# A change to a kernel

A Trainium2 kernel in raw Bass. Each change is traced through the code before it is run; then its result is given, and at the end why.

## The inputs

From the reference program:

~~~python
D_MODEL = 2048
BATCH = 1
SEQ = 128
DEPTH = 2
DEC_BATCH = 1
DEC_SEQ = 128
PAST_LEN = 128
GRID_W = 64
D_MIX = D_MODEL
HEAD_DIM = 128
N_HEADS = (D_MIX // 2) // HEAD_DIM
N_KV_HEADS = 2
GROUP = N_HEADS // N_KV_HEADS
D_ATTN = N_HEADS * HEAD_DIM
D_KV = N_KV_HEADS * HEAD_DIM
ROPE_THETA = 10000.0
Q_BLOCK = 128
D_CONV = D_MIX // 4
CONV_WIDTH = 3
D_RWKV = D_MIX // 4
RWKV_HEAD = 64
RWKV_HEADS = D_RWKV // RWKV_HEAD
DECAY_RANK = 32
A_RANK = 32
GATE_RANK = 96
D_RWKV_IN = 3 * D_RWKV + DECAY_RANK + A_RANK + GATE_RANK
D_IN = D_ATTN + 2 * D_KV + 3 * D_CONV + D_RWKV_IN
SPLIT_IN = [D_ATTN, D_ATTN + D_KV, D_ATTN + 2 * D_KV, D_ATTN + 2 * D_KV + D_CONV,
            D_ATTN + 2 * D_KV + 2 * D_CONV, D_ATTN + 2 * D_KV + 3 * D_CONV]
SPLIT_RWKV = [D_RWKV, 2 * D_RWKV, 3 * D_RWKV, 3 * D_RWKV + DECAY_RANK,
              3 * D_RWKV + DECAY_RANK + A_RANK]
D_FF = -(-(8 * D_MODEL) // (3 * 256)) * 256
N_MOD = 6
EPS = 1e-6
GN_EPS = 64e-5
def setup_inputs(seed: int = 0) -> dict:
    key = jax.random.key(seed)
    ks = jax.random.split(key, 32)
    def nrm(i, shape, scale):
        return jax.random.normal(ks[i], shape, jnp.float32) * scale
    L, D = DEPTH, D_MODEL
    return {
        'x_prompt': nrm(0, (BATCH, SEQ, D), 1.0),
        'x_sample': nrm(1, (DEC_BATCH, DEC_SEQ, D), 1.0),
        'cache_k': nrm(2, (DEC_BATCH, L, PAST_LEN, N_KV_HEADS, HEAD_DIM), 1.0),
        'cache_v': nrm(3, (DEC_BATCH, L, PAST_LEN, N_KV_HEADS, HEAD_DIM), 1.0),
        'state_rwkv': nrm(4, (DEC_BATCH, L, 2, RWKV_HEADS, RWKV_HEAD, RWKV_HEAD), 0.1),
        'c': nrm(5, (DEC_BATCH, D), 1.0),
        'c_ctx': nrm(6, (D,), 1.0),
        'w_ada': nrm(7, (L, D, N_MOD * D), D ** -0.5),
        'b_ada': nrm(8, (L, N_MOD * D), 0.01),
        'norm_g': 1.0 + nrm(9, (L, 4, D), 0.05),
        'w_in': nrm(10, (L, D, D_IN), D ** -0.5),
        'q_norm': 1.0 + nrm(11, (L, HEAD_DIM), 0.05),
        'k_norm': 1.0 + nrm(12, (L, HEAD_DIM), 0.05),
        'conv_w': nrm(13, (L, CONV_WIDTH, D_CONV), CONV_WIDTH ** -0.5),
        'rwkv_mu': 0.5 + nrm(14, (L, D_RWKV_IN), 0.1),
        'rwkv_w0': nrm(15, (L, 2, D_RWKV), 1.0),
        'rwkv_w_up': nrm(16, (L, 2, DECAY_RANK, D_RWKV), 0.1),
        'rwkv_a0': nrm(17, (L, 2, D_RWKV), 0.1),
        'rwkv_a_up': nrm(18, (L, 2, A_RANK, D_RWKV), 0.1),
        'rwkv_g_up': nrm(19, (L, GATE_RANK, D_RWKV), GATE_RANK ** -0.5),
        'rwkv_k_k': 0.85 + nrm(20, (L, D_RWKV), 0.02),
        'rwkv_k_a': 1.0 + nrm(21, (L, D_RWKV), 0.02),
        'rwkv_r_k': nrm(22, (L, RWKV_HEADS, RWKV_HEAD), 0.1),
        'rwkv_ln_g': 1.0 + nrm(23, (L, D_RWKV), 0.05),
        'rwkv_ln_b': nrm(24, (L, D_RWKV), 0.01),
        'w_out': nrm(25, (L, D_MIX, D), D_MIX ** -0.5),
        'w_gate': nrm(26, (L, D, D_FF), D ** -0.5),
        'w_up': nrm(27, (L, D, D_FF), D ** -0.5),
        'w_down': nrm(28, (L, D_FF, D), D_FF ** -0.5),
    }
def setup_inputs(seed=0):
    import zlib
    import numpy as np
    out = dict(_drawn_inputs(seed))
    spreads = {}
    factors = {'state_rwkv': 8.0, 'q_norm': 8.0, 'rwkv_ln_g': 6.694, 'rwkv_ln_b': 54.455}
    for name, (base, spread) in spreads.items():
        noise = np.random.default_rng([zlib.crc32(name.encode()), seed]).standard_normal(out[name].shape)
        drawn = base * np.exp(spread * noise) if base else spread * noise
        out[name] = __import__('jax').numpy.asarray(drawn.astype(out[name].dtype))
    for name, factor in factors.items():
        out[name] = (out[name] * factor).astype(out[name].dtype)
    return out
~~~

## The kernel

This version passes the check below. Parts that the changes do not touch are left out, as marked.

~~~python
from contextlib import ExitStack
import numpy as np
import concourse.bass as bass
from concourse import mybir
F32 = mybir.dt.float32
F32R = mybir.dt.float32r
U32 = mybir.dt.uint32
ALU = mybir.AluOpType
ACT = mybir.ActivationFunctionType
AX = mybir.AxisListType.X
P = 128
LAYERS = 2
D = 2048
KT = D // P
NW = 512
# ... lines 16 to 20 left out
D_RW = 512
RW_HEADS, RH = 8, 64
FT = D_RW // P
OFF_CONV = D_ATT
OFF_RW = OFF_CONV + 3 * D_CONV
RANK, GATE_RANK = 32, 96
D_RWIN = 3 * D_RW + 2 * RANK + GATE_RANK
# ... lines 28 to 33 left out
LEVELS = 6
CPT = KT // 2
LEAD = 4
SLOTS = 2 * LEAD
WIN_TILES = -(-D_IN // NW)
WIN_LAST = D_IN - (WIN_TILES - 1) * NW
OUT_TILES = D // NW
FF_TILES = D_FF // NW
# ... lines 42 to 44 left out
Q_WOUT = Q_ADA2 + 16 * 2
Q_FFN = Q_WOUT + OUT_TILES * 2
Q_LAYER = Q_FFN + FF_TILES * 6
ADA_EARLY = 8
FFN_CHUNKS = 3 * CPT
C_ID, C_BO, C_BM, C_LV = 0, 128, 256, 384
C_I2 = C_LV + LEVELS * HALF
# ... lines 52 to 58 left out
COL_MU, COL_W0, COL_A0, COL_KK, COL_KA, COL_RK, COL_LG, COL_LB, COL_CV = 0, 14, 22, 30, 34, 38, 42, 46, 50
ROWS_P = 62
COL_NG = ROWS_P
# ... lines 62 to 68 stand in the diff
def constants():
    c = np.zeros((P, C_ALL), np.float32)
    i = np.arange(P)
# ... lines 72 to 75 left out
    for n in range(LEVELS):
# ... lines 77 to 97 left out
def hybrid_trunk(nc, A, O):
    ctx = ExitStack()
    with ctx:
        def sb(name, shape, dt=F32, at=ctx):
            return at.enter_context(nc.sbuf_tensor(name, shape, dt))
        def sem(name):
            return ctx.enter_context(nc.semaphore(name))
# ... lines 105 to 117 left out
        wg = sb("wg", [GATE_RANK, D_RW])
# ... lines 119 to 121 left out
        s0all = sb("s0all", [P, 2, FT, RH])
# ... lines 123 to 128 left out
        bank = [ctx.enter_context(nc.psum_tensor(f"bank{i}", [P, NW], F32)) for i in range(8)]
# ... lines 130 to 147 left out
        with ExitStack() as ph:
            uT = sb("uT", [P, 14, 2, 130], F32, ph)
            with ExitStack() as ph2:
# ... lines 151 to 156 left out
                xg = sb("xg", [GATE_RANK, 2, P], F32, ph2)
                wS = sb("wS", [64, 2, P], F32, ph2)
                gS = sb("gS", [GATE_RANK, P], F32, ph2)
# ... lines 160 to 177 left out
        with ExitStack() as ph:
            o = sb("o", [P, 2, D], F32, ph)
            with ExitStack() as ph2:
                xs = sb("xs", [P, 2, D], F32, ph2)
                tf = sb("tf", [P, 2, NW], F32, ph2)
# ... lines 183 to 201 left out
        passed = sem("passed")
        con_in, c_in, x_in = sem("con_in"), sem("c_in"), sem("x_in")
        cs_done = sem("cs_done")
        raw_full = [sem(f"raw_full{n}") for n in range(SLOTS)]
        hi_ready, lo_ready = sem("hi_ready"), sem("lo_ready")
        chunk_used = sem("chunk_used")
        rows_out, ada_post = sem("rows_out"), sem("ada_post")
        evac_v, evac_s = sem("evac_v"), sem("evac_s")
        par_rows, par_tabs = sem("par_rows"), sem("par_tabs")
        prm_zero, cols_T = sem("prm_zero"), sem("cols_T")
        end_pe, end_act, end_dve, end_pool = sem("end_pe"), sem("end_act"), sem("end_dve"), sem("end_pool")
        vsteps, fsteps = sem("vsteps"), sem("fsteps")
        sq_in, ms_in, rs_in, xs_in = sem("sq_in"), sem("ms_in"), sem("rs_in"), sem("xs_in")
        nt_T, nt_f, nt_hi, nt_lo = sem("nt_T"), sem("nt_f"), sem("nt_hi"), sem("nt_lo")
        nt_m, nt_fa = sem("nt_m"), sem("nt_fa")
        rg_m, rg_T = sem("rg_m"), sem("rg_T")
        rr_v, rp_T = sem("rr_v"), sem("rp_T")
        ac_v, rw_S1, rw_S1s, rw_W2, rw_R2 = (sem(n) for n in ("ac_v", "rw_S1", "rw_S1s", "rw_W2", "rw_R2"))
        cv_T, cv_ch, cv_z, cv_m, cv_out = sem("cv_T"), sem("cv_ch"), sem("cv_z"), sem("cv_m"), sem("cv_out")
        at_ms, at_rs, at_qk, at_T = sem("at_ms"), sem("at_rs"), sem("at_qk"), sem("at_T")
# ... lines 222 to 227 stand in the diff
        rw_stage, rw_lr, rw_sig, rw_aa = sem("rw_stage"), sem("rw_lr"), sem("rw_sig"), sem("rw_aa")
        rw_s0, rw_VS, rw_Vt, rw_c, rw_E = sem("rw_s0"), sem("rw_VS"), sem("rw_Vt"), sem("rw_c"), sem("rw_E")
        rw_kr, rw_A, rw_m, rw_S0s = sem("rw_kr"), sem("rw_A"), sem("rw_m"), sem("rw_S0s")
        rw_bo, rw_bon, rw_bg, rw_bgT, rw_bgs = sem("rw_bo"), sem("rw_bon"), sem("rw_bg"), sem("rw_bgT"), sem("rw_bgs")
        rw_mA = sem("rw_mA")
        rw_bv, rw_lo = sem("rw_bv"), sem("rw_lo")
        rw_R, rw_Rs, rw_SA, rw_SAs = sem("rw_R"), sem("rw_Rs"), sem("rw_SA"), sem("rw_SAs")
        lv_X0, lv_C, lv_U, lv_Us, lv_XM, lv_X = (sem(n) for n in ("lv_X0", "lv_C", "lv_U", "lv_Us", "lv_XM", "lv_X"))
        rw_Y, rw_ST, rw_y, rw_mean, rw_yc, rw_y2 = (sem(n) for n in ("rw_Y", "rw_ST", "rw_y", "rw_mean", "rw_yc", "rw_y2"))
        rw_var, rw_vs, rw_vr, rw_o, rw_hi = (sem(n) for n in ("rw_var", "rw_vs", "rw_vr", "rw_o", "rw_hi"))
        ST_v, st_out, y_out = sem("ST_v"), sem("st_out"), sem("y_out")
        ff_s, ff_g, ff_u, ff_T, ff_hi, ff_lo, dn_out = (sem(n) for n in (
# ... lines 240 to 243 left out
        def ffn_base(l, j):
            return l * Q_LAYER + Q_FFN - 2 + 6 * j + (2 * min(j - 1, ADA_EARLY) if l + 1 < LAYERS else 0)
# ... lines 246 to 251 left out
        def settle(eng):
            eng.sem_inc(passed, 1)
        def phase_end(eng, who, l, k):
            settle(eng)
            eng.drain().then_inc(ENDS[who], 1)
            for name, s in ENDS.items():
                if name != who:
                    eng.wait_ge(s, l * BARS + k + 1)
            settle(eng)
# ... lines 261 to 283 left out
        def _(sp):
# ... lines 285 to 289 left out
            def load(q, c, src, width=NW):
                sp.wait_ge(chunk_used, q * 4 + (c + 1))
                sp.dma_start(rawW[:, c % SLOTS, :, 0:width], src).then_inc(raw_full[c % SLOTS], 16)
            def load_tile(q, w, n0, width=NW):
                for c in range(CPT):
                    load(q, c, w[:, 2 * c:2 * c + 2, bass.ds(n0, width)], width)
# ... lines 296 to 299 left out
            for l in range(LAYERS):
                wada, win, wout, wgate, wup, wdown = (A[n][l].rearrange("(k p) n -> p k n", p=P) for n in (
                    "w_ada", "w_in", "w_out", "w_gate", "w_up", "w_down"))
                ql = l * Q_LAYER
# ... lines 304 to 336 left out
        def _(act):
            def hi(q, c0, c1, width=NW):
                for c in range(c0, c1):
                    act.wait_ge(raw_full[c % SLOTS], q * 8 + 16 * (c // SLOTS + 1))
                    act.wait_ge(chunk_used, q * 4 + (c + 1 + SLOTS - LEAD))
                    act.activation(hiW[:, c % LEAD, :, 0:width], rawW[:, c % SLOTS, :, 0:width],
                                   ACT.Copy).then_inc(hi_ready, 1)
            def tile_done(q):
                act.wait_ge(chunk_used, q * 4 + (CPT + SLOTS))
            def evac(q, out, b, width=NW):
                tile_done(q)
                act.activation(out, bank[b][:, 0:width], ACT.Copy).then_inc(evac_s, 1)
            def squares(xs, src):
                for g in range(2):
                    act.activation(xs[:, g], src[:, g], ACT.Square, accum_out=ss[:, g:g + 1]).then_inc(sq_in, 1)
            def norm(it, tf, sh):
                act.wait_ge(nt_m, it + 1)
                for b in range(8):
                    g, kq = b % 2, b // 2
                    if g == 0:
                        act.wait_ge(nt_T, it * 8 + (b + 2))
                        if kq:
                            act.wait_ge(nt_lo, it * 8 + b)
                        for j in range(4):
                            k = 4 * kq + j
                            e = act.activation(tf[:, 1, j * P:(j + 1) * P], bank[5 + b % 4][:, j * P:(j + 1) * P], ACT.Identity,
                                               bias=modT[:, sh, k, 1:2], scale=modT[:, sh + 1, k, 1:2])
                        e.then_inc(nt_fa, 1)
                        act.wait_ge(nt_f, it * 4 + (kq + 1))
                    else:
                        act.wait_ge(nt_fa, it * 4 + (kq + 1))
                    act.activation(actH[:, 4 * kq:4 * kq + 4, g * P:(g + 1) * P],
                                   tf[:, b % 2].rearrange("p (k t) -> p k t", k=4), ACT.Copy).then_inc(nt_hi, 1)
# ... lines 370 to 400 left out
            def win(l, i0, i1):
                qw, sw = l * Q_LAYER + Q_WIN, l * (WIN_TILES + OUT_TILES)
                for i in range(i0, i1):
                    t = i // CPT
                    width = WIN_LAST if t == WIN_TILES - 1 else NW
                    act.wait_ge(raw_full[i % SLOTS], qw * 8 + 16 * (t + 1))
                    act.wait_ge(chunk_used, qw * 4 + (i + 1 + SLOTS - LEAD))
                    act.activation(hiW[:, i % LEAD, :, 0:width], rawW[:, i % SLOTS, :, 0:width],
                                   ACT.Copy).then_inc(hi_ready, 1)
                    if i >= CPT + LEAD - 1 and i % CPT == LEAD - 1:
                        win_out(l, t - 1)
            def win_out(l, t):
                n0, width = t * NW, WIN_LAST if t == WIN_TILES - 1 else NW
                act.wait_ge(chunk_used, (l * Q_LAYER + Q_WIN) * 4 + (t * CPT + CPT + SLOTS))
                act.activation(proj[:, 1, n0:n0 + width], bank[(1, 3)[t % 2]][:, 0:width], ACT.Copy).then_inc(evac_s, 1)
            def heads_in(l, g):
# ... lines 417 to 424 left out
                act.activation(qT[:, 0:4], bank[4][:].rearrange("p (h t) -> p h t", h=4), ACT.Copy).then_inc(at_ca, 1)
                act.wait_ge(at_T, it * 3 + 3)
                act.activation(kT[:, :, 0:nk].rearrange("p v (s t) -> p s v t", t=P),
                               bank[6][:, 0:2 * nk].rearrange("p (s v t) -> p s v t", v=2, t=P), ACT.Copy).then_inc(at_ca, 1)
# ... lines 429 to 437 left out
            def probs(l, g):
                it = l * 2 + g
                act.wait_ge(at_PT, it * 2 + 1)
                for k in range(g + 1):
                    e = act.activation(pT[:, k, 0:4], bank[4 + 2 * k][:].rearrange("p (h t) -> p h t", h=4), ACT.Copy)
                e.then_inc(at_pa, 1)
            def heads_out(l, g):
                act.wait_ge(at_O, (l * 2 + g) * 2 + 1)
                act.activation(mixF[:, 0:4, g * P:(g + 1) * P], bank[6][:].rearrange("p (h t) -> p h t", h=4),
                               ACT.Copy).then_inc(at_oa, 1)
            def conv(l):
                for g in range(2):
                    act.wait_ge(cv_T, l * 6 + (g + 1))
                    act.activation(chT[:, g], bank[4 + g][:].rearrange("p (f t) -> p f t", f=4), ACT.Copy).then_inc(cv_ch, 1)
            def turn_u(l, b):
                act.wait_ge(u_T, l * 7 + (2 * b + 1))
                act.activation(uT[:, 4 * b:4 * b + 4, 0, 1:129], bank[(6, 4)[b % 2]][:].rearrange("p (f t) -> p f t", f=4),
                               ACT.Copy).then_inc(u_a, 1)
            def turn_low(l):
# ... lines 457 to 468 stand in the diff
                    act.activation(gS[:], wg[:, bass.ds(f * P, P)], ACT.Copy).then_inc(rw_stage, 1)
                    act.wait_ge(rw_lo, it + 1)
# ... lines 471 to 482 left out
                    act.activation(Vt[:], bank[3][:, 0:256].rearrange("p (g c) -> p g c", g=2), ACT.Copy).then_inc(rw_Vt, 1)
# ... lines 484 to 491 left out
                    act.activation(actH[:, part], mixF[:, part], ACT.Copy).then_inc(mix_hi, 1)
                    act.wait_ge(rw_R, it + 1)
                    act.activation(Rs, bank[6][:].rearrange("p (n i) -> p n i", n=4), ACT.Copy).then_inc(rw_Rs, 1)
                    def levels(n, q, first=False):
                        for w in range(2):
                            for d in range(2):
                                if w or not first:
                                    act.wait_ge(lv_U, n + (2 * w + d + 3))
                                    act.activation(U[:, d], bank[d][:, 0:4 * HALF].rearrange("p (s t) -> p s t", s=4),
                                                   ACT.Copy).then_inc(lv_Us, 1)
                            if w == 0 and first:
                                act.wait_ge(rw_bgT, it + 1)
# ... lines 504 to 510 stand in the diff
                        for d in range(2):
                            hs = halves[d][half]
                            e = act.activation(SA[hs, 2 * d:2 * d + 2], bank[7][hs, 2 * d * P:(2 * d + 2) * P].rearrange(
                                "p (n i) -> p n i", n=2), ACT.Copy, scale=-1.0)
                        e.then_inc(said, 1)
                    act.wait_ge(rw_ST, it + 1)
                    act.activation(STs[:], bank[1][:, 0:2 * RH].rearrange("p (d j) -> p d j", d=2), ACT.Copy).then_inc(ST_v, 1)
                    act.wait_ge(ST_v, it + 1)
# ... lines 519 to 524 stand in the diff
                    act.activation(yy[3], yy[2], ACT.Sqrt).then_inc(rw_vr, 1)
                    act.wait_ge(rw_o, it + 1)
                    act.activation(actH[:, bass.ds(f + 12, 1), :], yy[0].unsqueeze(1), ACT.Copy).then_inc(rw_hi, 1)
                    act.wait_ge(st_out, it * 32 + 32)
                    settle(act)
            def ffn(l):
                ql = l * Q_LAYER
                def gate(q, j):
                    tile_done(q)
                    for g in range(2):
                        act.activation(sg[:, g], bank[g][:], ACT.Sigmoid).then_inc(ff_s, 1)
                def turned(j):
                    for g in range(2):
                        act.wait_ge(ff_T, l * (2 * FF_TILES) + j * 2 + (g + 1))
                        act.activation(ffH[:, :, g * P:(g + 1) * P],
                                       bank[4 + g][:].rearrange("p (k t) -> p k t", k=4), ACT.Copy).then_inc(ff_hi, 1)
                def high(j, i0, i1):
                    for i in range(i0, i1):
                        at = place(l, j, i)
                        before = place(l, j, i - LEAD) if i >= LEAD else place(l, j - 1, i + FFN_CHUNKS - LEAD) if j > 1 else at - LEAD
                        act.wait_ge(raw_full[at % SLOTS], 16 * (at // SLOTS + 1))
                        act.wait_ge(chunk_used, before + 1 + SLOTS)
                        act.activation(hiW[:, i % LEAD], rawW[:, at % SLOTS], ACT.Copy).then_inc(hi_ready, 1)
                hi(ql + Q_FFN, 4, 12)
                gate(ql + Q_FFN, 0)
                hi(ql + Q_FFN + 2, 4, 12 if not ada_in(l, 1) else 8)
                if l + 1 < LAYERS:
                    high(1, 0, 4)
                    for j in range(1, FF_TILES):
                        high(j, 4, 12)
                        act.wait_ge(ff_u, l * FF_TILES + j)
                        act.wait_ge(chunk_used, place(l, j, CPT - 1) + 1 + SLOTS)
                        for g in range(2):
                            act.activation(sg[:, g], bank[g][:], ACT.Sigmoid).then_inc(ff_s, 1)
                        turned(j - 1)
                        high(j, 12, 16)
                        if 2 <= j < 7:
                            parameters(l + 1, j - 2)
                        high(j, 16, 28)
                else:
                    with act.Fori(1, FF_TILES) as j:
                        qb = act.snap(ql + (Q_FFN - 2) + j * 6)
                        hi(qb, 4, 12)
                        act.wait_ge(ff_u, l * FF_TILES + j)
                        gate(qb, j)
                        turned(j - 1)
                        hi(qb + 2, 4, 12)
                        hi(qb + 4, 4, 12)
                turned(FF_TILES - 1)
                hi(ffn_base(l, FF_TILES - 1) + 6, 4, 8)
# ... lines 575 to 578 left out
            act.activation(csv, bank[0][:, 0:2 * KT].rearrange("p (g k) -> p g k", g=2), ACT.Copy).then_inc(cs_done, 1)
            act.wait_ge(x_in, 32)
            for l in range(LAYERS):
                ql = kept(act, l * Q_LAYER)
                squares(xs, x)
# ... lines 584 to 586 left out
                phase_end(act, "act", l, 0)
                win(l, 0, 4)
                norm(l * 2, tf, 0)
# ... lines 590 to 612 left out
                turn_u(l, 1)
                win(l, 68, 76)
                turn_u(l, 2)
# ... lines 616 to 640 stand in the diff
        @block.gpsimd
        def _(pool):
            def power(out, in_):
                n = in_.shape[1]
                return pool.tensor_tensor(out, in_, mhalf.to_broadcast([P, n]), ALU.pow)
            def stats(n, l):
                pool.wait_ge(ms_in, l * 4 + (n + 1))
                power(rstd, ms).then_inc(rs_in, 1)
            pool.wait_ge(con_in, 16)
            pool.memset(s0bd[:], 0.0).then_inc(rw_s0, 1)
            for l in range(LAYERS):
                pool.wait_ge(sq_in, l * 8 + 2)
                settle(pool)
                pool.tensor_scalar(ms, ss, 1.0 / D, EPS, ALU.mult, ALU.add).then_inc(ms_in, 1)
                stats(0, l)
                pool.wait_ge(rs_in, l * 4 + 1)
                settle(pool)
                for g in range(2):
                    pool.tensor_scalar(xs[:, g], x[:, g], rstd[:, g:g + 1], None, ALU.mult).then_inc(xs_in, 1)
                phase_end(pool, "pool", l, 0)
                pool.wait_ge(at_ms, l + 1)
                power(qst[:, 104:124], qst[:, 84:104]).then_inc(at_rs, 1)
                pool.wait_ge(at_PT, l * 4 + 4)
                settle(pool)
                pool.memset(mT[:], 0.0).then_inc(cv_z, 1)
# ... lines 666 to 678 stand in the diff
                        e = pool.tensor_copy(s0bd[hs, :, hs], s0all[hs, :, bass.ds(f, 1), :].rearrange("p d f j -> p (d f) j"))
                    e.then_inc(rw_s0, 1)
                    pool.wait_ge(rw_s0, it + 2)
                    unit = con[:, C_I2:C_I2 + HALF].unsqueeze(1).broadcast_to([P, 4, HALF])
                    pool.wait_ge(rw_v, it + 1)
                    settle(pool)
                    for d in range(2):
                        pool.tensor_copy(X[:, d, :, 0:HALF], unit)
                    for d in range(2):
                        pool.wait_ge(rw_mA, it * 2 + (d + 1))
                        for k, hs in enumerate(halves[0]):
                            settle(pool)
                            pool.tensor_copy(AC[hs, d], AE[hs, d, :, hs]).then_inc(ac_v, 1)
                            pool.wait_ge(ac_v, it * 4 + (2 * d + k + 1))
                    settle(pool)
# ... lines 694 to 697 left out
                    pool.wait_ge(lv_C, it * (2 * LEVELS) + 2)
                    settle(pool)
                    for d in range(2):
                        e = pool.tensor_tensor(X[:, d, :, HALF:P], CT[:, d], unit, ALU.add)
# ... lines 702 to 708 stand in the diff
                            settle(pool)
                            pool.tensor_tensor(CT[:, d], AC[:, d],
                                               con[:, bass.ds(v * HALF + C_LV, HALF)].unsqueeze(1).broadcast_to([P, 4, HALF]),
# ... lines 712 to 732 stand in the diff
                    for n in range(2):
                        k = 2 * c + n
                        for g in range(2):
                            out = bank[banks[g]][:, 0:width]
                            Hk, Lk = actH[:, k, g * P:(g + 1) * P], actL[:, k, g * P:(g + 1) * P]
                            mm(out, Hk, hiW[:, c % LEAD, n, 0:width], k == 0, False)
                            mm(out, Hk, loW[:, c % SLOTS, n, 0:width], False, False)
                            e = mm(out, Lk, hiW[:, c % LEAD, n, 0:width], False, k == KT - 1)
                    e.then_inc(chunk_used, 1)
# ... lines 742 to 744 left out
            def ada_chunks(q, c0, c1, b, k0=None):
                for c in range(c0, c1):
                    pe.wait_ge(raw_full[c % SLOTS], q * 8 + 16 * (c // SLOTS + 1))
                    for n in range(2):
                        k = 2 * c + n if k0 is None else k0 + 2 * (c - c0) + n
# ... lines 750 to 756 left out
            def ada(q, a):
                for t in range(2):
                    pe.wait_ge(rows_out, a + (t + 1))
                    ada_chunks(q + 2 * t, 0, CPT, 2 * t)
# ... lines 761 to 771 left out
            def norm(it, xs):
                for b in range(8):
                    g, kq = b % 2, b // 2
                    if b < 2:
                        pe.wait_ge(xs_in, it * 2 + (g + 1))
                    if b >= 4:
                        pe.wait_ge((nt_f, nt_fa)[g], it * 4 + (kq - 1))
                    for j in range(4):
                        e = pe.transpose(bank[4 + b % 4][:, j * P:(j + 1) * P], xs[:, g, (4 * kq + j) * P:(4 * kq + j + 1) * P], ident)
                    e.then_inc(nt_T, 1)
            def win(l, i0, i1):
                sl = l * S_LAYER
                for i in range(i0, i1):
                    t, c = i // CPT, i % CPT
                    width = WIN_LAST if t == WIN_TILES - 1 else NW
# ... lines 787 to 790 left out
                    pe.wait_ge(lo_ready, sl * 4 + (i + 1))
                    for n in range(2):
                        k = 2 * c + n
                        for g in range(2):
                            out = bank[2 * (t % 2) + g][:, 0:width]
                            Hk, Lk = actH[:, k, g * P:(g + 1) * P], actL[:, k, g * P:(g + 1) * P]
                            mm(out, Hk, hiW[:, i % LEAD, n, 0:width], k == 0, False)
                            mm(out, Hk, loW[:, i % SLOTS, n, 0:width], False, False)
                            e = mm(out, Lk, hiW[:, i % LEAD, n, 0:width], False, k == KT - 1)
# ... lines 800 to 864 left out
            def turn_u(l, b):
                evacuated(l, 6 + b)
                for g in range(2):
# ... lines 868 to 871 left out
                    else:
                        pe.wait_ge((u_a, u_v)[g], l * 3 + 1)
# ... lines 874 to 876 left out
                    e.then_inc(u_T, 1)
            def turn_low(l):
                evacuated(l, 9)
                pe.wait_ge(u_a, l * 3 + 2)
                settle(pe)
                for g in range(2):
                    c = OFF_RW + 12 * P
                    pe.transpose(bank[4][0:64, g * P:(g + 1) * P], proj[:, g, c:c + 64], ident)
# ... lines 885 to 898 stand in the diff
                    mm(bank[6][:, 0:256], gS[:], flat(xg[:])).then_inc(rw_lr, 1)
                    pe.wait_ge(rw_sq, it + 1)
# ... lines 901 to 911 left out
                    for d in range(2):
# ... lines 913 to 916 left out
                        for m, left in enumerate((be, ga)):
                            if d == 1 and m == 1:
                                pe.wait_ge(rw_mA, it * 2 + 1)
                                settle(pe)
# ... lines 921 to 940 left out
                    settle(pe)
                    def levels(n, m, v, first=False):
                        for w in range(2):
                            for d in range(2):
                                pe.wait_ge(lv_C, n + (2 * w + d + 1))
                                pe.wait_ge(lv_X, n + (2 * w + d + 1))
                                settle(pe)
# ... lines 948 to 953 left out
                            for d in range(2):
# ... lines 955 to 957 left out
                                settle(pe)
# ... lines 959 to 979 left out
                    pe.wait_ge(lv_X, it * (2 * LEVELS) + (2 * LEVELS + 2))
# ... lines 981 to 1029 left out
            def ffn(l):
                sl = l * S_LAYER
# ... lines 1032 to 1057 left out
                def block_with_ada(j):
                    for i in range(FFN_CHUNKS):
# ... lines 1060 to 1074 left out
                        pe.wait_ge(lo_ready, (sl + S_FFN - 2 + 6 * j) * 4 + (i + 1))
                        for m in range(2):
                            for g in range(2):
                                if i < 2 * CPT:
                                    k, H, L, b, last = 2 * (i % CPT) + m, actH, actL, 2 * (i // CPT), KT - 1
                                else:
                                    k, H, L, b, last = 2 * (i % 2) + m, ffH, ffL, (0, 4)[((i - 2 * CPT) // 2) % 2], 3
# ... lines 1082 to 1088 left out
                        if i == 2 * CPT - 1 and ada_in(l, j - 1):
                            turn_rows(rows1[:, 0], 7).then_inc(ada_post, 1)
                gemm(sl + S_FFN, (0, 1), normed=l * 16 + 8)
                gemm(sl + (S_FFN + 2), (2, 3))
# ... lines 1093 to 1095 left out
                else:
                    with pe.Fori(1, FF_TILES) as j:
                        sb_ = pe.snap(sl + (S_FFN - 2) + j * 6)
                        pe.wait_ge(ff_g, l * FF_TILES + j)
                        pe.wait_ge(dn_out, l * (4 * FF_TILES) + j * 4 - 1)
                        gemm(sb_, (0, 1))
                        pe.wait_ge(dn_out, l * (4 * FF_TILES) + j * 4)
                        turn(j - 1)
                        gemm(sb_ + 2, (2, 3))
# ... lines 1105 to 1107 left out
                down(sl + (S_FFN + 4 + 6 * (FF_TILES - 1)), FF_TILES - 1)
# ... lines 1109 to 1114 left out
            for l in range(LAYERS):
                ql = kept(pe, l * Q_LAYER)
                if l == 0:
                    with pe.Fori(0, 4) as i:
                        ada(kept(pe, ql + Q_ADA01 + i * 4), kept(pe, l * 8 + i * 2))
                pe.wait_ge(par_rows, l * (13 * 16) + 13 * 16)
                settle(pe)
# ... lines 1122 to 1124 left out
                phase_end(pe, "pe", l, 0)
                norm(l * 2, xs)
                sl = kept(pe, l * S_LAYER)
# ... lines 1128 to 1149 left out
                win(l, 58, 66)
                turn_u(l, 1)
                win(l, 66, 74)
# ... lines 1153 to 1172 stand in the diff
            R = Steps(dve, fsteps, FSTEPS)
            TT, TS, STT = dve.tensor_tensor, dve.tensor_scalar, dve.scalar_tensor_tensor
            def lo(s, c0, c1, width=NW):
                for c in range(c0, c1):
                    dve.wait_ge(hi_ready, s * 4 + (c + 1))
                    slot = c % SLOTS
                    TT(loW[:, slot, :, 0:width], rawW[:, slot, :, 0:width], hiW[:, c % LEAD, :, 0:width].bitcast(F32),
                       ALU.subtract).then_inc(lo_ready, 1)
            def tile_done(q):
                dve.wait_ge(chunk_used, q * 4 + (CPT + SLOTS))
            def evac(q, out, b, width=NW):
                tile_done(q)
                dve.tensor_copy(out, bank[b][:, 0:width]).then_inc(evac_v, 1)
# ... lines 1186 to 1194 left out
            def scaled(it, xs):
# ... lines 1196 to 1198 left out
                for g in range(2):
                    TS(xs[:, g], x[:, g], rstd[:, g:g + 1], None, ALU.mult).then_inc(xs_in, 1)
            def norm(it, tf, sh, ng):
                bias = lambda p: col[:, COL_B + p * KT:COL_B + (p + 1) * KT].unsqueeze(2).broadcast_to([P, KT, 2])
                S.step(TT(modT[:, sh], modT[:, sh], bias(sh), ALU.add))
                S.step(TT(modT[:, sh + 1], modT[:, sh + 1], bias(sh + 1), ALU.add))
                S.step(TS(modT[:, sh + 1], modT[:, sh + 1], 1.0, None, ALU.add))
                TT(modT[:, sh + 1], modT[:, sh + 1],
                   col[:, COL_NG + ng * KT:COL_NG + (ng + 1) * KT].unsqueeze(2).broadcast_to([P, KT, 2]), ALU.mult).then_inc(nt_m, 1)
                dve.wait_ge(nt_m, it + 1)
                def low(b):
                    g, kq = b % 2, b // 2
                    dve.wait_ge(nt_hi, it * 8 + (b + 1))
                    a = slice(4 * kq, 4 * kq + 4), slice(g * P, (g + 1) * P)
                    TT(actL[:, a[0], a[1]], tf[:, b % 2].rearrange("p (k t) -> p k t", k=4),
                       actH[:, a[0], a[1]].bitcast(F32), ALU.subtract).then_inc(nt_lo, 1)
                for b in range(0, 8, 2):
                    kq = b // 2
                    dve.wait_ge(nt_T, it * 8 + (b + 1))
                    if b >= 2:
                        dve.wait_ge(nt_lo, it * 8 + (b - 1))
                    for j in range(4):
                        k = 4 * kq + j
                        e = TS(tf[:, 0, j * P:(j + 1) * P], bank[4 + b % 4][:, j * P:(j + 1) * P],
                               modT[:, sh + 1, k, 0:1], modT[:, sh, k, 0:1], ALU.mult, ALU.add)
                    e.then_inc(nt_f, 1)
                    low(b)
                    low(b + 1)
            def residual(it, part, ng):
# ... lines 1228 to 1233 left out
                for g in range(2):
                    for n in range(4):
                        c = slice(n * NW, (n + 1) * NW)
                        dve.wait_ge(rg_T, it * 8 + (4 * g + n + 1))
                        S.mark(STT(xs[:, g, c], o[:, g, c], rstd[:, g:g + 1], bank[4 * g + n][:], ALU.mult, ALU.mult))
                    S.sync()
                    S.mark(TT(x[:, g], x[:, g], xs[:, g], ALU.add))
            def win(l, i0, i1):
                sl = l * S_LAYER
                for i in range(i0, i1):
                    t, slot = i // CPT, i % SLOTS
                    width = WIN_LAST if t == WIN_TILES - 1 else NW
                    dve.wait_ge(hi_ready, sl * 4 + (i + 1))
# ... lines 1247 to 1250 left out
            def win_out(l, t):
                n0, width = t * NW, WIN_LAST if t == WIN_TILES - 1 else NW
                dve.wait_ge(chunk_used, (l * Q_LAYER + Q_WIN) * 4 + (t * CPT + CPT + SLOTS))
                dve.tensor_copy(proj[:, 0, n0:n0 + width], bank[(0, 2)[t % 2]][:, 0:width]).then_inc(evac_v, 1)
# ... lines 1255 to 1335 left out
            def turn_u(l, b):
                dve.wait_ge(u_T, l * 7 + (2 * b + 2))
# ... lines 1338 to 1343 stand in the diff
                S.sync()
                for n, (k, w, out) in enumerate(lr):
                    S.mark(TS(tmp3[0:w, n], tmp3[0:w, n], muh[0:w, k:k + 1], None, ALU.mult))
                S.sync()
                for n, (k, w, out) in enumerate(lr):
                    e = STT(out[:], uT[0:w, k, :, 1:129], omu[0:w, k:k + 1], tmp3[0:w, n], ALU.mult, ALU.add)
                e.then_inc(lr_mix, 1)
# ... lines 1351 to 1357 stand in the diff
                    for n in range(3):
                        a = uT[:, bass.ds(f + 4 * n, 1)]
# ... lines 1360 to 1364 left out
                    for n in range(3):
                        a = uT[:, bass.ds(f + 4 * n, 1), :, 1:129].rearrange("p f g t -> p (f g) t")
# ... lines 1367 to 1411 left out
                    for d in range(2):
# ... lines 1413 to 1416 left out
                        settle(dve)
# ... lines 1418 to 1450 left out
                    for v in range(LEVELS // 2):
                        levels(it * (2 * LEVELS) + v * 4, it * (2 * LEVELS - 2) + v * 4, v, first=v == 0)
# ... lines 1453 to 1465 left out
                    dve.wait_ge(rw_y, it + 1)
                    dve.wait_ge(rw_mean, it + 1)
# ... lines 1468 to 1473 stand in the diff
                    dve.wait_ge(rw_vr, it + 1)
                    R.step(dve.reciprocal(y3, y3))
# ... lines 1476 to 1480 left out
                    TT(actL[:, bass.ds(f + 12, 1)], y0.unsqueeze(1), actH[:, bass.ds(f + 12, 1)].bitcast(F32),
                       ALU.subtract).then_inc(rw_lo, 1)
# ... lines 1483 to 1485 left out
            def ffn(l):
                ql = l * Q_LAYER
                sl = l * S_LAYER
# ... lines 1489 to 1513 left out
                def down_all(q, s, last=False):
                    for n in range(4):
                        if n < 2 or not last:
                            lo(s, 4 + 2 * n, 6 + 2 * n)
                        down(q, n)
                def low(j, i0, i1):
                    for i in range(i0, i1):
                        slot = place(l, j, i) % SLOTS
                        dve.wait_ge(hi_ready, (sl + S_FFN - 2 + 6 * j) * 4 + (i + 1))
                        TT(loW[:, slot], rawW[:, slot], hiW[:, i % LEAD].bitcast(F32), ALU.subtract).then_inc(lo_ready, 1)
                def block_with_ada(j):
                    low(j, 4, 12)
                    dve.wait_ge(chunk_used, place(l, j, CPT - 1) + 1 + SLOTS)
# ... lines 1527 to 1532 left out
                    dve.wait_ge(chunk_used, place(l, j, 2 * CPT - 1) + 1 + SLOTS)
# ... lines 1534 to 1538 left out
                    for n in range(4):
# ... lines 1540 to 1543 left out
                        dve.wait_ge(chunk_used, place(l, j, 2 * CPT + 2 * n + 1) + 1 + SLOTS)
# ... lines 1545 to 1560 left out
                else:
                    with dve.Fori(1, FF_TILES) as j:
# ... lines 1563 to 1568 left out
                        lo(sb_ + 2, 4, 12)
# ... lines 1570 to 1574 left out
                down_all(ffn_base(l, FF_TILES - 1) + 6, sl + (S_FFN + 4 + 6 * (FF_TILES - 1)), last=True)
# ... lines 1576 to 1579 left out
            dve.sem_inc(rw_lo, 1)
# ... lines 1581 to 1584 left out
            for l in range(LAYERS):
                ql = kept(dve, l * Q_LAYER)
                S.start(l)
                if l == 0:
                    dve.memset(prm[:, 0], 0.0).then_inc(prm_zero, 1)
                    with dve.Fori(0, 4) as i:
                        ada(kept(dve, ql + Q_ADA01 + i * 4), i, kept(dve, l * 8 + i * 2))
# ... lines 1592 to 1596 left out
                phase_end(dve, "dve", l, 0)
                sl = kept(dve, l * S_LAYER)
                win(l, 0, 4)
                norm(l * 2, tf, 0, 0)
# ... lines 1601 to 1636 left out
                win(l, 60, 68)
                turn_u(l, 1)
                win(l, 68, 76)
# ... lines 1640 to 1667 stand in the diff
OUTS = {"y_prompt": (1, P, D), "y_sample": (1, P, D), "new_k": (1, LAYERS, P, NKV, HD), "new_v": (1, LAYERS, P, NKV, HD),
        "new_rwkv": (1, LAYERS, 2, RW_HEADS, RH, RH)}
def build(nc, shapes):
# ... lines 1671 to 1682 left out
~~~

## The check

Each version is built for the chip and then run in the instruction-level simulator with its race detector on. The run must end, and the outputs must be finite and agree with the reference within bounds. A version can fail by a data race, a semaphore race, a deadlock, NaN or inf, wrong values, a read of memory that it has not written, or a refusal by the build. The simulator fills memory that was never written with NaN and refuses most reads of bytes that still belong to an earlier tile.

## Change 1, to the kernel above

~~~diff
--- before.py
+++ after.py
@@ -62,7 +62,7 @@
 COL_B = COL_NG + 4 * KT
 COLS = COL_B + 6 * KT
 VSTEPS, FSTEPS = 68, 27
-BARS = 7
+BARS = 5
 S_WOUT = WIN_TILES * 2
 S_FFN = S_WOUT + OUT_TILES * 2
 S_LAYER = S_FFN + FF_TILES * 6
@@ -222,6 +222,7 @@
         at_ca, at_cv, at_S, at_mx = sem("at_ca"), sem("at_cv"), sem("at_S"), sem("at_mx")
         at_P, at_Pn, at_PT, at_pa, at_pv = sem("at_P"), sem("at_Pn"), sem("at_PT"), sem("at_pa"), sem("at_pv")
         at_O, at_oa, at_ov, kv_out = sem("at_O"), sem("at_oa"), sem("at_ov"), sem("kv_out")
+        u_l, u_z = sem("u_l"), sem("u_z")
         u_T, u_a, u_v, mix_hi = sem("u_T"), sem("u_a"), sem("u_v"), sem("mix_hi")
         lr_mix, lr_act, ab_z = sem("lr_mix"), sem("lr_act"), sem("ab_z")
         rw_v, rw_sq, rw_nrm, rw_ns, rw_rs = sem("rw_v"), sem("rw_sq"), sem("rw_nrm"), sem("rw_ns"), sem("rw_rs")
@@ -457,12 +458,12 @@
                 act.wait_ge(u_T, l * 7 + 7)
                 act.activation(uT[0:64, 12, :, 1:129], bank[4][0:64, 0:256].rearrange("p (g t) -> p g t", g=2), ACT.Copy)
                 act.activation(uT[0:GATE_RANK, 13, :, 1:129],
-                               bank[4][0:GATE_RANK, 256:512].rearrange("p (g t) -> p g t", g=2), ACT.Copy)
+                               bank[4][0:GATE_RANK, 256:512].rearrange("p (g t) -> p g t", g=2), ACT.Copy).then_inc(u_l, 1)
             def rwkv(l):
                 act.wait_ge(lr_mix, l + 1)
                 act.activation(xwa[0:32], xwa[0:32], ACT.Tanh)
                 act.activation(xg[:], xg[:], ACT.Sigmoid).then_inc(lr_act, 1)
-                with act.Fori(0, FT) as f:
+                for f in range(FT):
                     it = kept(act, l * FT + f)
                     qa = kept(act, l * Q_LAYER + Q_ADA2 + f * 8)
                     act.activation(wS[:], wla[:, :, bass.ds(f * P, P)], ACT.Copy)
@@ -504,7 +505,7 @@
                                 act.activation(bgt, bank[7][:].rearrange("p (d n j) -> p d n j", d=2, n=2),
                                                ACT.Copy).then_inc(rw_bgs, 1)
                     levels(it * (2 * LEVELS), qa + 2, first=True)
-                    with act.Fori(1, LEVELS // 2) as v:
+                    for v in range(1, LEVELS // 2):
                         levels(kept(act, it * (2 * LEVELS) + v * 4), kept(act, qa + 2 + v * 2))
                     for half, (done, said) in enumerate(((rw_S1, rw_S1s), (rw_SA, rw_SAs))):
                         act.wait_ge(done, it + 1)
@@ -519,6 +520,8 @@
                     for d in range(2):
                         act.dma_start(O["new_rwkv"][0][l][d].rearrange("(f h) i j -> f (h i) j", h=2)[f],
                                       STs[:, d]).then_inc(st_out, 16)
+                    if f == FT - 1:
+                        hi(l * Q_LAYER + Q_WOUT, 0, 2)
                     act.wait_ge(rw_yc, it + 1)
                     act.activation(yy[1], yy[0], ACT.Square).then_inc(rw_y2, 1)
                     act.wait_ge(rw_vs, it + 1)
@@ -616,25 +619,23 @@
                 win(l, 76, 80)
                 win_out(l, WIN_TILES - 1)
                 turn_low(l)
-                phase_end(act, "act", l, 1)
                 rwkv(l)
-                phase_end(act, "act", l, 2)
-                hi(ql + Q_WOUT, 0, 4)
+                hi(ql + Q_WOUT, 2, 4)
                 for i in range(2):
                     q = ql + Q_WOUT + i * 4
                     hi(q, 4, 12)
                     evac(q, o[:, 1, 2 * i * NW:(2 * i + 1) * NW], 1)
                     hi(q + 2, 4, 12)
                     evac(q + 2, o[:, 1, (2 * i + 1) * NW:(2 * i + 2) * NW], 3)
+                phase_end(act, "act", l, 1)
+                squares(xs, o)
+                phase_end(act, "act", l, 2)
+                squares(xs, x)
+                norm(l * 2 + 1, tf, 3)
+                ffn(l)
                 phase_end(act, "act", l, 3)
                 squares(xs, o)
                 phase_end(act, "act", l, 4)
-                squares(xs, x)
-                norm(l * 2 + 1, tf, 3)
-                ffn(l)
-                phase_end(act, "act", l, 5)
-                squares(xs, o)
-                phase_end(act, "act", l, 6)
             act.dma_start(O["y_prompt"][0], x[:, 0, :]).then_inc(y_out, 16)
             act.dma_start(O["y_sample"][0], x[:, 1, :]).then_inc(y_out, 16)
             act.wait_ge(y_out, 32)
@@ -666,13 +667,14 @@
                 pool.wait_ge(at_O, l * 4 + 4)
                 settle(pool)
                 pool.memset(uT[:, :, :, 0:1], 0.0)
-                pool.memset(uT[:, :, :, 129:130], 0.0)
-                phase_end(pool, "pool", l, 1)
+                pool.memset(uT[:, :, :, 129:130], 0.0).then_inc(u_z, 1)
+                pool.wait_ge(u_T, l * 7 + 7)
+                settle(pool)
                 pool.memset(AE[:], 0.0)
                 pool.memset(BF[:], 0.0).then_inc(ab_z, 1)
                 pool.wait_ge(ab_z, l + 1)
                 settle(pool)
-                with pool.Fori(0, FT) as f:
+                for f in range(FT):
                     it = kept(pool, l * FT + f)
                     for h in range(2):
                         hs = slice(RH * h, RH * h + RH)
@@ -702,7 +704,7 @@
                     e.then_inc(lv_X0, 1)
                     pool.wait_ge(lv_X0, it + 1)
                     settle(pool)
-                    with pool.Fori(1, LEVELS) as v:
+                    for v in range(1, LEVELS):
                         n = kept(pool, it * (2 * LEVELS) + v * 2)
                         for d in range(2):
                             pool.wait_ge(lv_U, n + (d + 1))
@@ -712,21 +714,22 @@
                                                ALU.mult).then_inc(lv_C, 1)
                     pool.wait_ge(lv_C, it * (2 * LEVELS) + 2 * LEVELS)
                     settle(pool)
+                phase_end(pool, "pool", l, 1)
+                stats(1, l)
                 phase_end(pool, "pool", l, 2)
-                phase_end(pool, "pool", l, 3)
-                stats(1, l)
-                phase_end(pool, "pool", l, 4)
                 pool.memset(o[:], 0.0)
                 stats(2, l)
-                phase_end(pool, "pool", l, 5)
+                phase_end(pool, "pool", l, 3)
                 stats(3, l)
-                phase_end(pool, "pool", l, 6)
+                phase_end(pool, "pool", l, 4)
         @block.tensor
         def _(pe):
             def mm(out, a, b, start=True, stop=True):
                 return pe.matmul(out, a, b, start=start, stop=stop, skip_group_check=True)
-            def gemm(s, banks, width=NW, normed=None):
+            def gemm(s, banks, width=NW, normed=None, mixed=None):
                 for c in range(CPT):
+                    if mixed is not None and c == CPT - 1:
+                        pe.wait_ge(rw_lo, mixed)
                     if normed is not None:
                         pe.wait_ge(nt_lo, normed + 2 * (c // 2) + 2)
                     pe.wait_ge(lo_ready, s * 4 + (c + 1))
@@ -885,14 +888,16 @@
                     e = pe.transpose(bank[4][0:GATE_RANK, 256 + g * P:256 + (g + 1) * P], proj[:, g, c + 64:c + 160], ident)
                 e.then_inc(u_T, 1)
             def rwkv(l):
-                pe.wait_ge(lr_act, l + 1)
+                pe.wait_ge(u_v, l * 3 + 3)
                 settle(pe)
-                with pe.Fori(0, FT) as f:
+                for f in range(FT):
                     it = kept(pe, l * FT + f)
                     qa = kept(pe, l * Q_LAYER + Q_ADA2 + f * 8)
                     flat = lambda t: t.rearrange("p g t -> p (g t)")
                     ada_chunks(qa, 0, 8, 7)
+                    pe.wait_ge(lr_act, l + 1)
                     pe.wait_ge(rw_stage, it + 1)
+                    settle(pe)
                     for d in range(2):
                         mm(bank[1][:, d * 256:(d + 1) * 256], wS[0:32, d], flat(xwa[0:32]))
                         mm(bank[2][:, d * 256:(d + 1) * 256], wS[32:64, d], flat(xwa[32:64]))
@@ -1153,20 +1158,21 @@
                 turn_u(l, 2)
                 win(l, 74, 80)
                 turn_low(l)
-                phase_end(pe, "pe", l, 1)
                 rwkv(l)
-                phase_end(pe, "pe", l, 2)
+                pe.wait_ge(ST_v, (l + 1) * FT)
                 for i in range(4):
                     free(l, WIN_TILES + i)
-                    gemm(sl + (S_WOUT + i * 2), (0, 1) if i % 2 == 0 else (2, 3))
-                phase_end(pe, "pe", l, 3)
+                    if i == 1:
+                        pe.wait_ge(rw_vs, (l + 1) * FT)
+                    gemm(sl + (S_WOUT + i * 2), (0, 1) if i % 2 == 0 else (2, 3), mixed=(l + 1) * FT + 1)
+                phase_end(pe, "pe", l, 1)
                 residual(l * 2, 2)
-                phase_end(pe, "pe", l, 4)
+                phase_end(pe, "pe", l, 2)
                 norm(l * 2 + 1, xs)
                 ffn(l)
-                phase_end(pe, "pe", l, 5)
+                phase_end(pe, "pe", l, 3)
                 residual(l * 2 + 1, 5)
-                phase_end(pe, "pe", l, 6)
+                phase_end(pe, "pe", l, 4)
         @block.vector
         def _(dve):
             S = Steps(dve, vsteps, VSTEPS)
@@ -1338,6 +1344,9 @@
                 dve.tensor_copy(uT[:, 4 * b:4 * b + 4, 1, 1:129],
                                 bank[(6, 4)[b % 2] + 1][:].rearrange("p (f t) -> p f t", f=4)).then_inc(u_v, 1)
             def rwkv(l):
+                dve.wait_ge(u_l, l + 1)
+                dve.wait_ge(u_z, l + 1)
+                dve.wait_ge(u_a, l * 3 + 3)
                 lr = ((12, 64, xwa), (13, GATE_RANK, xg))
                 for n, (k, w, out) in enumerate(lr):
                     S.mark(TT(tmp3[0:w, n], uT[0:w, k, :, 0:128], uT[0:w, k, :, 2:130], ALU.add))
@@ -1351,7 +1360,7 @@
                 dve.wait_ge(lr_mix, l + 1)
                 settle(dve)
                 flat = lambda t: t.rearrange("p g t -> p (g t)")
-                with dve.Fori(0, FT) as f:
+                for f in range(FT):
                     it = kept(dve, l * FT + f)
                     qa = kept(dve, l * Q_LAYER + Q_ADA2 + f * 8)
                     R.start(it)
@@ -1468,6 +1477,8 @@
                     TT(y0, y0, bank[2][:, 0:256], ALU.subtract).then_inc(rw_yc, 1)
                     tile_done(qa + 6)
                     dve.tensor_copy(rows3[:, 1], bank[3][:]).then_inc(rr_v, 1)
+                    if f == FT - 1:
+                        lo(l * S_LAYER + S_WOUT, 0, 2)
                     dve.wait_ge(rw_yc, it + 1)
                     dve.wait_ge(rw_var, it + 1)
                     TS(y2, bank[2][:, 256:512], GN_EPS, None, ALU.add).then_inc(rw_vs, 1)
@@ -1640,28 +1651,26 @@
                 turn_u(l, 2)
                 win(l, 76, 80)
                 win_out(l, WIN_TILES - 1)
-                phase_end(dve, "dve", l, 1)
                 rwkv(l)
-                phase_end(dve, "dve", l, 2)
-                lo(sl + S_WOUT, 0, 4)
+                lo(sl + S_WOUT, 2, 4)
                 for i in range(2):
                     q, s = ql + Q_WOUT + i * 4, sl + (S_WOUT + i * 4)
                     lo(s, 4, 12)
                     evac(q, o[:, 0, 2 * i * NW:(2 * i + 1) * NW], 0)
                     lo(s + 2, 4, 12)
                     evac(q + 2, o[:, 0, (2 * i + 1) * NW:(2 * i + 2) * NW], 2)
-                phase_end(dve, "dve", l, 3)
+                phase_end(dve, "dve", l, 1)
                 residual(l * 2, 2, 1)
-                phase_end(dve, "dve", l, 4)
+                phase_end(dve, "dve", l, 2)
                 scaled(l * 2 + 1, xs)
                 norm(l * 2 + 1, tf, 3, 2)
                 if l + 1 < LAYERS:
                     dve.memset(prm[:, 0], 0.0).then_inc(prm_zero, 1)
                 ffn(l)
-                phase_end(dve, "dve", l, 5)
+                phase_end(dve, "dve", l, 3)
                 residual(l * 2 + 1, 5, 3)
                 S.end()
-                phase_end(dve, "dve", l, 6)
+                phase_end(dve, "dve", l, 4)
 INS = ["x_prompt", "x_sample", "cache_k", "cache_v", "state_rwkv", "c", "c_ctx", "w_ada", "b_ada", "norm_g", "w_in",
        "q_norm", "k_norm", "conv_w", "rwkv_mu", "rwkv_w0", "rwkv_w_up", "rwkv_a0", "rwkv_a_up", "rwkv_g_up",
        "rwkv_k_k", "rwkv_k_a", "rwkv_r_k", "rwkv_ln_g", "rwkv_ln_b", "w_out", "w_gate", "w_up", "w_down"]
~~~

### Trace

1. Hunks in order.
   - `BARS` goes 7→5, the stride of the `end_*` counts.
   - New semaphores `u_l` and `u_z`.
   - Act `turn_low` increments `u_l`.
   - The act, pool, PE and DVE `rwkv` loops change from `Fori` to `range`. So do act's `v` loop and pool's `v` loop.
   - Act runs `hi(...Q_WOUT, 0, 2)` inside f=3, then `hi(..., 2, 4)` after the loop. It touches rawW and hiW slots 0 and 1.
   - Act, pool, PE and DVE lose the barriers before and after `rwkv`, and the rest are renumbered.
   - Pool increments `u_z` on the second halo memset, and waits on `u_T` before the AE and BF memsets.
   - PE `gemm` gains `mixed`, a wait on `rw_lo` at c=7.
   - PE `rwkv` waits on `u_v` first, and on `lr_act` after `ada_chunks(qa, 0, 8, 7)`, which writes bank 7.
   - PE waits on `ST_v` before the w_out tiles (banks 0–3), and on `rw_vs` at tile i=1.
   - DVE `rwkv` waits on `u_l`, `u_z` and `u_a`. It runs `lo(..., 0, 2)` inside f=3 and `lo(..., 2, 4)` after.

2. Barrier counts. Each engine now calls `phase_end` with k = 0, 1, 2, 3, 4. The wait is `l * BARS + k + 1`: 1..5 in layer 0 and 6..10 in layer 1. Five increments a layer match BARS=5. Pool's work lands as follows: `stats(1)` after k=1, `memset(o)` and `stats(2)` after k=2, `stats(3)` after k=3. Act's squares of o come after k=1, squares of x after k=2, squares of o after k=3. These pair as before. Any use of `BARS` in the SP lines is left out, so nothing is inferred from it.

3. Does the unrolling break an index? `f` and `v` become integers. `bass.ds(f * P, P)`, `bass.ds(f, 1)`, `[f]` and `v * HALF + C_LV` all accept integers. `kept(act, l * Q_LAYER)` already takes an integer in the passing code. `if f == FT - 1` needs a Python integer and has one. The semaphore arithmetic for it = 0, 1, 3 (layer 0) and 7 (last) is the same as the looped form. Closed.

4. Is uT ready for DVE without the barrier? Rows 12 and 13 are written by act: two activations, the second with `u_l`. ScalarE is strict FIFO in the Trainium skill's TensorE page, so the second's completion stands for both. Act's three `turn_u` copies increment `u_a` to 3l+3, which DVE waits for. The halo columns 0 and 129 come from two pool memsets. The second carries `u_z`; each core takes its share of the first before the second, so all cores done with the second means both are done. DVE's own g=1 half is written by its own earlier copies, and `S.sync()` and the `lr_mix` wait come before the f loop reads it. Closed by `dve.wait_ge(u_z, l + 1)` and its neighbours.

5. Pool now clears AE and BF early. Might those bytes overlap attention or projection buffers of the earlier scope? The wait is `u_T >= 7l+7`, the last transpose of proj. That transpose follows `evacuated(l, 9)`, the tenth tile. D_IN = 1536 + 1536 + 1696 = 4768, which is 10 tiles, so index 9 is the last. DVE's last evacuation comes after its attention, conv and `turn_u(l, 2)`, and act's likewise. So reaching 7l+7 implies those engines have left the earlier scope, and PE has read proj. Any DMA from that scope is waited on in lines left out. DVE's tmp3 writes follow `u_l`, which follows the same `u_T`. Act's wS writes follow `lr_mix`. Closed on the printed lines.

6. PE's first rwkv work, bank 7. `turn_u` uses `(6,4)[b%2]` for act and the next bank for DVE: b=0 gives 6/7, b=1 gives 4/5, b=2 gives 6/7. Bank 7's last reader is DVE in b=2, whose `u_v` reaches 3l+3. PE waits for exactly that. Bank 4 holds the `turn_low` results, read by act before `u_l`. PE writes banks 1, 2 and 6 only after `lr_act`, which follows `lr_mix`, which follows `u_l`; act's bank 6 copy is earlier in act's order. Banks 1 and 2 were evacuated before `turn_low`. Closed.

7. Do act and DVE overwrite actH or actL while PE still runs win matmuls? Act's `win_out(l, WIN_TILES - 1)` waits on `chunk_used` for all 80 win chunks, and DVE's does the same. Both precede `rwkv`. mixF written by DVE's conv is read by act after `lr_mix`. Closed.

8. Early hi/lo for w_out. A base of 8 makes `chunk_used` n+8 after n chunks. The last f's ada spans 32 chunks ending at q*4, with q = l*Q_LAYER+Q_WOUT. `hi` c=0 wants q*4+5, so q*4-3 chunks used; c=1 wants q*4-2. PE runs ada inside `rwkv`, and DVE's `tile_done(qa + 6)` waits for all 32 of them. The raw load of c=0 needs count q*4+1, an earlier ada chunk. So act's added wait can be met before `rw_yc`, and `rw_yc` is incremented by DVE before its `lo` call. DVE's `lo` needs only `hi_ready`, which act gives without waiting on anything after that `lo`. No cycle. Then c=2, 3, then 4..11: c=4 wants chunk 0 of w_out used, which PE can do since `lo` 0 is done. The `hi_ready` and `lo_ready` order is still 0, 1, 2, 3, 4.

9. Which actH tiles does the GEMM read before `rw_lo`? Chunk c reads k = 2c and 2c+1. c=6 reads k=12, 13, from f=0 and 1. Within f=3, act waits `rw_lo >= it+1`; with DVE's initial `sem_inc(rw_lo, 1)` this means f=2 is done, and PE depends on act's later work in f=3. c=7 reads k=14, 15 after `rw_lo >= (l+1)*4+1`: 5, then 9, the exact totals. The k<12 parts are split by act before `rw_R`. DVE's matching low half is in lines left out; anything before its `rw_yc` is covered, since act's `rw_y2` follows `rw_yc` and PE's variance product needs `rw_y2`'s square. The gap 1476–1480 lies between the reciprocal and the last low split, where the normalisation finishes.

10. Banks of w_out. Tile 0 uses 0 and 1. Bank 1's late reader is act's STs copy, closed by `pe.wait_ge(ST_v, (l + 1) * FT)`. Bank 0's level outputs after the first level are consumed through `lv_Us`. Tile 1 uses 2 and 3: DVE reads bank 3 into rows3 and then bank 2 with `rw_vs` in that order, so `rw_vs >= (l+1)*4` covers both. DVE lines 1483–1485 and the PE tail are left out; a bank read there cannot be checked.

11. o is first in its scope, as uT is, so o likely covers uT (14*2*130*4 = 14560 bytes) and 1824 bytes more of 16384. DVE and act write o only after a whole w_out tile. That includes c=7 and so the last `rw_lo`; all DVE reads of uT precede it. The STs DMA could overlap only past uT, in o[:, 1], which act writes after `act.wait_ge(st_out, it * 32 + 32)`. xs and tf are touched after barrier 1. Closed.

12. Two semaphores more: the named ones add up to about 135, under the 256 on the core, of which some are reserved.

13. Weighing. No printed line leaves an unordered access or an unmet wait. The riskiest new access is the w_out GEMM overlapping the last rwkv tail. It is closed by `pe.wait_ge(rw_lo, mixed)`, the `ST_v` wait and the `rw_vs` wait. The remaining doubt is in the left-out tails. The forecast is a pass.

Verdict before the run: it passes the check (chance of passing: 77 in 100).

### Result

The version passed the check. It also gave the right result on a Trainium2 chip.

## Why change 1 passed

A near version failed with a data race:

~~~text
RaceCondition: Single-core race (core 0)
READ(uT) without proper synchronization with prior op WRITE(uT) which is Pool instruction #13, but this READ is only synchronized with Pool instructions through #12.
Prior Instruction I-4346 :  PL Memset out=[dt.float32@uT_set:[[3640, 128], [130, 28]]] mode=Const constant=0 
Current Instruction I-18145 : DVE TensorTensor wait:S[u_a]>=3 out=[dt.float32@tmp3_set:[[768, 64], [1, 256]]] in=[dt.float32@uT_set+3120:[[3640, 64], [130, 2], [1, 128]], dt.float32@uT_set+3122:[[3640, 64], [130, 2], [1, 128]]] op=AluOpType.add  update:S[vsteps]++1
~~~

From that version to this one:

~~~diff
--- before.py
+++ after.py
@@ -223,5 +223,5 @@
         at_P, at_Pn, at_PT, at_pa, at_pv = sem("at_P"), sem("at_Pn"), sem("at_PT"), sem("at_pa"), sem("at_pv")
         at_O, at_oa, at_ov, kv_out = sem("at_O"), sem("at_oa"), sem("at_ov"), sem("kv_out")
-        u_l = sem("u_l")
+        u_l, u_z = sem("u_l"), sem("u_z")
         u_T, u_a, u_v, mix_hi = sem("u_T"), sem("u_a"), sem("u_v"), sem("mix_hi")
         lr_mix, lr_act, ab_z = sem("lr_mix"), sem("lr_act"), sem("ab_z")
@@ -668,5 +668,5 @@
                 settle(pool)
                 pool.memset(uT[:, :, :, 0:1], 0.0)
-                pool.memset(uT[:, :, :, 129:130], 0.0)
+                pool.memset(uT[:, :, :, 129:130], 0.0).then_inc(u_z, 1)
                 pool.wait_ge(u_T, l * 7 + 7)
                 settle(pool)
@@ -1346,4 +1346,5 @@
             def rwkv(l):
                 dve.wait_ge(u_l, l + 1)
+                dve.wait_ge(u_z, l + 1)
                 dve.wait_ge(u_a, l * 3 + 3)
                 lr = ((12, 64, xwa), (13, GATE_RANK, xg))
~~~

The change removes the barrier that stood between Pool's last work on `uT` and `rwkv` on the Vector engine. The halo columns 0 and 129 are written by Pool alone. DVE's first addition reads `uT[0:w, k, :, 0:128]` and `uT[0:w, k, :, 2:130]`, which touch both columns.

The near version lacks only `u_z`. Its message names Pool memset I-4346, `out=[dt.float32@uT_set:[[3640, 128], [130, 28]]]`. That is 28 single elements 130 apart from offset 0, which is column 0. The DVE reader starts at `uT_set+3120`, row 12 (12*2*130 = 3120). The read is reported synchronized only through Pool instruction #12, and the write is #13. The reader waits on `u_a`, which act raises and which says nothing about this memset.

The rule comes from the message: every writer on another engine needs a wait path to the reader. In the kernel before the change, `phase_end(pool, "pool", l, 1)` and DVE's matching `phase_end` supplied it.

Here `.then_inc(u_z, 1)` sits on the second memset, and `dve.wait_ge(u_z, l + 1)` precedes the read. The Trainium skill's GPSIMD page says that completion needs all eight cores. Each core does its share of the first memset before the second.

The trace in hindsight. The forecast was right. Step 4 decided it: it named the two halo memsets, the increment on the second and DVE's `u_z` wait; the increment and the wait are what the near version lacked. Steps 5, 9 and 10 rested partly on left-out lines: the former scope's DMA waits, DVE's low half of mixF and its remaining normalisation, and the tails of `rwkv` on DVE and PE. Step 11 took the placement of `o` over `uT` as likely. The simulator pass with the race detector, and the right result on the chip, settle these for the runs made; other schedules were not run.

To carry over. When a barrier between phases is replaced by single semaphores, list each engine that wrote the buffer, including small halo memsets on Pool, and find a wait at the reader that covers each one. Waits on the engines that wrote the main part do not by themselves cover the others.
